# A change to a kernel

A Trainium2 kernel in raw Bass. Each change is traced through the code before it is run; then its result is given, and at the end why.

## The inputs

From the reference program:

~~~python
D_MODEL = 2048
BATCH = 1
SEQ = 256
DEPTH = 1
N_MIXERS = 4
GROUP_WIDTH = D_MODEL // N_MIXERS
N_HEADS_GLA = 4
N_HEADS_GDN = 4
N_POOL_GROUPS = 4
N_HEADS_FOX = 4
HEAD_DIM = GROUP_WIDTH // 4
GLA_KEY_DIM = HEAD_DIM // 2
GLA_GATE_RANK = 16
GLA_GATE_TAU = 16.0
GDN_CONV = 4
POOL_WINDOWS = (2, 4, 8, 16)
POOL_GROUP_DIM = GROUP_WIDTH // N_POOL_GROUPS
CHUNK = 64
FOX_BLOCK = 128
D_FF = 256 * int(math.ceil(8 * D_MODEL / 3 / 256))
FFN_CONV = 3
EPS = 1e-6
IN_SPLITS = (
    N_HEADS_GLA * GLA_KEY_DIM,
    N_HEADS_GLA * GLA_KEY_DIM,
    GROUP_WIDTH,
    GROUP_WIDTH,
    GLA_GATE_RANK,
    3 * GROUP_WIDTH,
    GROUP_WIDTH,
    N_HEADS_GDN,
    N_HEADS_GDN,
    GROUP_WIDTH,
    GROUP_WIDTH,
    GROUP_WIDTH,
    GROUP_WIDTH,
    N_HEADS_FOX,
)
IN_WIDTH = sum(IN_SPLITS)
SPLIT_IDX = tuple(sum(IN_SPLITS[:i + 1]) for i in range(len(IN_SPLITS) - 1))
HEAD_DIM_2 = 64
NSA_HEADS = 16
NSA_KV_HEADS = 2
NSA_HPG = NSA_HEADS // NSA_KV_HEADS
NEG = -1e30
def setup_inputs(seed=0):
    out = dict(first_inputs(seed))
    for name, value in second_inputs(seed + 1).items():
        if name != "x":
            out[name + "_2"] = value
    return out
def setup_inputs(seed=0):
    import zlib
    import numpy as np
    out = dict(_drawn_inputs(seed))
    spreads = {}
    factors = {'gla_w_lr': 3.4,
     'gla_b_lr': 8.0,
     'gla_norm': 4.491,
     'gdn_a_log': 6.163,
     'gdn_norm': 5.134,
     'pool_scale': 3.726,
     'fox_f_bias': 116.848,
     'ffn_conv_b': 8.0,
     'attn_norm_2': 7.218,
     'cmp_pos_k_2': 8.0,
     'sinks_2': 38.136,
     'ffn_norm_2': 41.7,
     'final_norm_2': 22.082,
     'cmp_pos_v_2': 8.0}
    for name, (base, spread) in spreads.items():
        noise = np.random.default_rng([zlib.crc32(name.encode()), seed]).standard_normal(out[name].shape)
        drawn = base * np.exp(spread * noise) if base else spread * noise
        out[name] = jnp.asarray(drawn.astype(out[name].dtype))
    for name, factor in factors.items():
        out[name] = (out[name] * factor).astype(out[name].dtype)
    return out
~~~

## The kernel

This version passes the check below. Parts that the changes do not touch are left out, as marked.

~~~python
from contextlib import ExitStack
import concourse.bass as bass
import numpy as np
from concourse import mybir
ALU = mybir.AluOpType
ACT = mybir.ActivationFunctionType
F32 = mybir.dt.float32
I32 = mybir.dt.int32
U32 = mybir.dt.uint32
X_AXIS = mybir.AxisListType.X
P = 128
T = 256
NT = T // P
# ... lines 14 to 20 left out
CH = 64
SUB = 16
SUBS = CH // SUB
# ... lines 24 to 28 left out
GLA_Q, GLA_K, GLA_V, GLA_G, GLA_LR = 0, 256, 512, 1024, 1536
GDN_QKV, GDN_G, GDN_B, GDN_A = 1552, 3088, 3600, 3604
POOL_U, FOX_Q, FOX_K, FOX_V, FOX_F, W1 = 3608, 4120, 4632, 5144, 5656, 5660
# ... lines 32 to 45 left out
VEC = {
    "norm_mix": (0, 0, 16), "norm_ffn": (0, 16, 16), "attn_norm": (0, 32, 16), "ffn_norm2": (0, 48, 16),
    "gdn_conv": (0, 64, 48), "gla_b": (0, 112, 2), "gla_norm": (0, 114, 1), "gdn_norm": (0, 115, 1), "pool_scale": (0, 116, 4),
# ... lines 49 to 54 left out
def tables():
    i = np.arange(P)
    same = (i[:, None] // CH) == (i[None, :] // CH)
# ... lines 58 to 69 left out
    row, col = i[:, None] % CH, np.arange(CH)[None, :]
    cols["gla_mask"] = (row <= col) & (row // SUB == col // SUB)
    spread = np.zeros((P, P + SUB))
    spread[:CH, SUB - 1:CH:SUB] = 1
    spread[CH:, CH + SUB - 1:P:SUB] = 1
# ... lines 75 to 78 left out
    reset[:, ::CH] = 0
# ... lines 80 to 95 left out
    at, off = {}, 0
    for name, c in cols.items():
        at[name] = (off, c.shape[1])
        off += c.shape[1]
    return at, np.concatenate([np.asarray(c, np.float32) for c in cols.values()], axis=1)
TAB_AT, TAB = tables()
# ... lines 102 to 110 stand in the diff
    "start_pe": (("bias_rows_ps", 1), ("vec_T", 1), ("mod_sum", 6), ("gate_sum", 4)),
    "late_loads": (("cmp_w_in", 16 * 6), ("wq_in", 0)),
    "start_act": (("cond", 1), ("vcols", 2), ("gate_out", 4), ("down_p1", 2), ("out2_p1", 2)),
    "seven_vec": (("down_sums", 1 + 4 * 44 + 14), ("out2_sums", 0)),
# ... lines 115 to 121 stand in the diff
    def __init__(self, eng, at, own):
        self.eng, self.at, self.own, self.n, self.turn = eng, at, own, {}, None
    def __call__(self, ins, name=None, wait=True):
        name = name or self.own
        ins.then_inc(self.at(name, 0)[0], 1)
        self.n[name] = self.n.get(name, 0) + 1
# ... lines 128 to 131 left out
        self.per, self.turn, self.before = per, i, dict(self.n)
# ... lines 133 to 138 left out
def build(nc, a, out, scratch, shifted):
    ctx = ExitStack()
    sb = lambda n, s, d=F32: ctx.enter_context(nc.sbuf_tensor(n, s, d))
    sems = {}
    def sem(name):
        name = STEP_OF[name][0] if name in STEP_OF else name
        if name not in sems:
            sems[name] = ctx.enter_context(nc.semaphore(name))
        return sems[name]
    def at(name, n):
        return sem(name), n + STEP_OF[name][1] if name in STEP_OF else n
    tab = sb("tab", [P, TAB.shape[1]])
# ... lines 151 to 155 left out
    vc = lambda name, k=0, n=1: vcols[:, VEC[name][0], VEC[name][1] + k:VEC[name][1] + k + n]
# ... lines 157 to 163 left out
    proj = sb("proj", [P, NT, W1])
# ... lines 165 to 169 left out
    flat_proj = proj[:].rearrange("p t n -> p (t n)")
    def carve(base, sizes):
        views, off = {}, 0
        for name, shape in sizes.items():
            n = int(np.prod(shape))
            v = base[:, off:off + n]
            if len(shape) == 2:
                v = v.rearrange("p (a b) -> p a b", b=shape[1])
            elif len(shape) == 3:
                v = v.rearrange("p (a b c) -> p a b c", b=shape[1], c=shape[2])
            views[name] = v
            off += n
        assert off <= base.shape[1], (off, base.shape)
# ... lines 183 to 192 left out
    mod |= carve(flat_proj[:, 3128:], {"late": (4, 2, MB)})
# ... lines 194 to 196 left out
    pair_buf = lambda n: (gla["pair"][:, 0], flat_hT[:, 0:1024], gla["pair"][:, 1], flat_hT[:, 1024:2048])[n]
    pair_view = lambda n: pair_buf(n).rearrange("p (s b t) -> p s b t", s=8, b=T // SUB)
    key_blocks = lambda t, i: proj[:, t, POOL_U + 512 * i:POOL_U + 512 * (i + 1)].rearrange("p (c m) -> p c m", c=4)
    far_scratch = proj[:, :, POOL_U + 1536:POOL_U + 1920]
    far_k = lambda i: far_scratch[:, :, 32 * i * (i - 1):32 * i * (i + 1)].rearrange("p g (c s) -> p g c s", c=4)
    far_q = proj[:, :, GLA_Q:GLA_Q + 192].rearrange("p g (c b t) -> p g c b t", c=4, b=SUBS - 1)
    gate_pairs = gates[:].rearrange("p g (q b n) -> p (g q) b n", b=2, n=NB)
    w_lr = pool["w_lr"][0:16, 0, :]
# ... lines 205 to 210 stand in the diff
    TURNS += [(GDN_QKV + 256 * j, P, 2, "vec") for j in range(6)] + [(GDN_G, P, 2, "act"), (GDN_G + 256, P, 2, "act")]
    FOX_T, POOL_T, GLA_T, GDN_T = 0, 4, 6, 11
    turn_bank = lambda g: g % 4 if g < GDN_T else 4 + g % 2
    def turn_taken(g):
        who = TURNS[g][3]
        return sem("turn_" + who), sum(t[3] == who for t in TURNS[:g + 1])
    gdn = carve(arena[:], {
        "in": (12, 260), "conv": (12, T), "gate": (4, T), "sq": (8, T), "beta": (1, 8), "z": (1, 8), "e": (1, 8), "l": (1, 8), "u1": (1, 8),
# ... lines 219 to 238 left out
    def s_blocks(lo, hi):
        first, home = [h for h in S_HOME if h[0] <= lo][-1]
        assert NB * (hi - first) <= home.shape[1]
# ... lines 242 to 280 left out
    in2_cols = lambda pos: slice(NB * IN2[pos], min(NB * IN2[pos] + NB, W2))
# ... lines 282 to 322 left out
    def _(sp):
# ... lines 324 to 387 left out
        for half in range(2):
# ... lines 389 to 445 left out
        for t in range(NT):
            for half in range(2):
                cols = slice(D // 2 * half, D // 2 * (half + 1))
# ... lines 449 to 452 left out
    def _(pool_eng):
        def mod_load(cols, j):
            pool_eng.dma_start(mod["ring"][:, j % 4], w_mod[:, 2 * j:2 * j + 2, cols]).then_inc(sem(f"mod_slot{j % 4}"), 16)
        for j in range(4):
            mod_load(slice(0, MB), j)
        pool_eng.memset(gates[:], 0.0).then_inc(sem("gates_zero"), 1)
        for j in range(4, MOD_UNITS):
            pool_eng.wait_ge(*at("mod_used", j - 3))
            mod_load(slice(0, MB), j)
        def mod_turn(i, paced):
            for j in range(MOD_UNITS):
                pool_eng.wait_ge(*at("mod_used", i * MOD_UNITS + (j - 3)))
                if paced:
                    pool_eng.wait_ge(*at("unit_used", i * 5 + (5 * j // MOD_UNITS - 8)))
                pool_eng.sem_inc(sem("pool_turn"), 1)
                mod_load(bass.ds(i * MB, MB), j)
        with pool_eng.Fori(1, SLOTS) as i:
            mod_turn(i, False)
        with pool_eng.Fori(SLOTS, 10) as i:
            mod_turn(i, True)
        plink = Chain(pool_eng, at, "pool_chain")
        pool_eng.wait_ge(*at("unit_used", SLOTS * BLK["out1"]))
        pu, pw, pw2 = pool["u"], pool["w"], pool["w2"]
        N = T + 16
        for buf in (pu, pw, pw2):
            ins = pool_eng.memset(buf[:, :, 0:16], 0.0)
            plink(ins, "pool_zero")
        g0, n0 = turn_taken(POOL_T + 1)
        pool_eng.wait_ge(g0, n0)
        plink(pool_eng.tensor_tensor(pw[:, :, 1:N], pu[:, :, 1:N], pu[:, :, 0:N - 1], ALU.add))
        plink(pool_eng.tensor_tensor(pw2[:, 1:4, 2:N], pw[:, 1:4, 2:N], pw[:, 1:4, 0:N - 2], ALU.add))
        plink(pool_eng.tensor_tensor(pw[:, 2:4, 4:N], pw2[:, 2:4, 4:N], pw2[:, 2:4, 0:N - 4], ALU.add))
        plink(pool_eng.tensor_tensor(pw2[:, 3:4, 8:N], pw[:, 3:4, 8:N], pw[:, 3:4, 0:N - 8], ALU.add))
        inv = tb("pool_inv").rearrange("p (g n) -> p g n", n=16)
        for g, win in enumerate(WINS):
            src = (pw, pw2)[g % 2]
            plink(pool_eng.tensor_tensor(src[:, g, 16:32], src[:, g, 16:32], inv[:, g, :], ALU.mult))
# ... lines 490 to 496 stand in the diff
                if n or j >= 4:
                    pool_eng.wait_ge(*at("mod_used", MOD_EARLY + n * MOD_UNITS + j - 3))
                pool_eng.dma_start(mod["late"][:, j % 4], w_mod[:, 2 * j:2 * j + 2, (10 + n) * MB:(11 + n) * MB]).then_inc(sem(f"mod_slot{j % 4}"), 16)
        def q_in(i, past):
            for k, col in enumerate((QA, QB)):
                ins = pool_eng.tensor_copy(hyb["q_in"][:, k], p2[:, :, bass.ds(i * P + (col + P * past), P)])
            ins.then_inc(sem("q_in"), 1)
        def scaled(i, past, u):
            t, br = UNITS[u]
            n = {"cmp": (7, 15)[t]}.get(br, P * (t + 1))
            pool_eng.wait_ge(*at("att_fac", at_unit(i, past, u + 1)))
            p = hyb["p"][:, u % 4, :, 0:n]
            pool_eng.tensor_tensor(p, p, hst["sum"][:, u, :].unsqueeze(2).to_broadcast([P, 2, n]), ALU.mult).then_inc(sem("att_p"), 1)
        def head_pair(i, past, more=True):
            for u in range(NU):
                scaled(i, past, u)
                if u == 0 and more:
                    pool_eng.wait_ge(*(at("att_turned", at_unit(i, past, -3)) if past else at("q_turned", 1)))
                    q_in(i, past + 1)
        pool_eng.wait_ge(*at("evac_act", EVB["in2"] + 2 + 5))
        pool_eng.wait_ge(*at("evac_vec", EVB["in2"] + 2 + 5))
        q_in(0, 0)
        head_pair(0, 0)
        with pool_eng.Fori(0, 6) as i:
            head_pair(i, 1)
        head_pair(0, 7, False)
        def gather(table, g, r, n):
            pool_eng.wait_ge(*at(f"free{n % ROWS}", n // ROWS + 1))
            pool_eng.indirect_dma_start(row_slots[n % ROWS], None, table, bass.IndirectOffsetOnAxis(expert[:, 0, TOP * g + r:TOP * g + r + 1], 0))\
                    .then_inc(sem(f"row{n % ROWS}"), 16)
        pool_eng.wait_ge(*at("experts", 1))
        for r in range(TOP):
            gather(a["peer_u_2"], 0, r, U_ROW(0, r))
        for g in range(GS):
            if g + 1 < GS:
                pool_eng.wait_ge(*at("experts", g + 2))
# ... lines 533 to 537 left out
    def _(act):
        link = Chain(act, at, "act_chain")
        act.wait_ge(*at("eps_in", 1))
        act.wait_ge(*at("c_in", 16))
        act.activation(c_col[:], c_col[:], ACT.Silu).then_inc(sem("cond"), 1)
# ... lines 543 to 566 left out
        def evac(blk, n, dst, tail, tiles=1, col0=0, scale=None):
            def one(turn, cols, b, w):
                act.wait_ge(*at("unit_used", turn + SLOTS * (blk + b + 1)))
                pair = 2 * (b % 2)
                if scale is None:
                    ins = act.copy(dst[:, 0:tiles, cols], ps[:, pair:pair + tiles, 0:w])
                else:
                    ins = act.activation(dst[:, 0, cols], ps[:, pair, 0:w], ACT.Copy, scale=scale)
# ... lines 575 to 578 left out
            if n % 2:
                one(0, slice((n - 1) * NB + col0, n * NB + col0), n - 1, NB)
            if tail:
                one(0, slice(n * NB + col0, n * NB + col0 + tail), n, tail)
# ... lines 583 to 596 left out
        for b in range(SLOTS):
            act.wait_ge(*at("unit_used", SLOTS * (SLOTS - 1) + b + 1))
            act.copy(proj[:, :, FIRST * b:FIRST * (b + 1)], ps[:, 2 * b:2 * b + 2, 0:FIRST]).then_inc(sem("evac_act"), 1)
        evac(BLK["in1"] + SLOTS, 7, proj, W1 - SLOTS * FIRST - 7 * NB, tiles=2, col0=SLOTS * FIRST)
# ... lines 601 to 625 left out
        for g in range(4):
            act.wait_ge(*at("pool_y", 1))
            act.activation(yT[:, 8 + g, :], ps[:, 5 + g // 2, T * (g % 2):T * (g % 2 + 1)], ACT.Copy, scale=vc("pool_scale", g))\
               .then_inc(sem("pool_out"), 1)
        act.wait_ge(*at("fox_out", 4))
        act.wait_ge(*at("fox_pT_out", 4))
        act_turn(act.activation(gla["q"], taken(GLA_T).rearrange("p (h t) -> p h t", h=2), ACT.Copy, scale=DK ** -0.5))
        for j in range(2):
            act_turn(act.copy(gla["gate"][:, 2 * j:2 * j + 2, :], taken(GLA_T + 2 + j).rearrange("p (h t) -> p h t", h=2)))
        log1p_exp(1, gla["e"], gla["e"])
        act.wait_ge(*at("gla_b", 1))
        act.activation(gla["z"], gla["b"], ACT.Exp).then_inc(sem("gla_eb"), 1)
        act.wait_ge(*at("gla_kd", 1))
        act.activation(gla["e"], gla["e"], ACT.Exp).then_inc(sem("gla_ekd"), 1)
        act.wait_ge(*at("far_diff", 1))
# ... lines 641 to 647 stand in the diff
                    act.wait_ge(*at("ke_turned", b + 1))
                    act.copy(gla["ke_tok"][0:CH, 4 * b:4 * b + 4, :], ps[0:CH, 5 + b, :].rearrange("p (n d) -> p n d", d=P)).then_inc(sem("ke_tok"), 1)
        act_table(SILU_TABLE)
        act.wait_ge(*turn_taken(GLA_T + 3))
        act.activation(gla["gate"], gla["gate"], ACT.Silu).then_inc(sem("gla_gate"), 1)
        act_table(EXP_AND_LOG)
# ... lines 654 to 660 left out
        head_norm(0, gla["pair"].rearrange("p a b -> p (a b)")[:, 0:1024])
        act.wait_ge(*at("mix_out", 2))
        gsm = lambda name: gdn[name][:, 0, :]
        by_tile = lambda v: v.rearrange("p (t h) -> p t h", t=NT)
        link(act.activation(gdn["decay"][:, 0, :], small[:, 8:12], ACT.Exp), "gdn_alog")
        log1p_exp(2, gdn["e"], gdn["l"])
        for j in range(2):
# ... lines 668 to 682 stand in the diff
        act_table(EXP_AND_LOG)
        act.wait_ge(*at("qk_sum", 1))
        link(act.activation(gdn["sq"].rearrange("p n t -> p (n t)"), ps[:, 4:8, :].rearrange("p a b -> p (a b)"), ACT.Ln, bias=stat[:, 30:31]), "qk_ln")
        act.activation(gdn["sq"], gdn["sq"], ACT.Exp, scale=-0.5).then_inc(sem("qk_root"), 1)
        act.wait_ge(*at("gdn_cum_out", 1))
        act.activation(gdn["ecum"], gdn["cum"], ACT.Exp).then_inc(sem("gdn_ecum"), 1)
# ... lines 689 to 692 left out
        for c2 in range(2):
            r = slice(CH * c2, CH * (c2 + 1))
# ... lines 695 to 708 left out
        for lv in range(1, len(LEVELS)):
            for j in range(2):
                act.wait_ge(*at("inv_x", 2 * lv - 1 + j))
                act.copy(flat("X")[:, NB * j:NB * (j + 1)], ps[:, 4 + j, :]).then_inc(sem("inv_x_out"), 1)
# ... lines 713 to 742 left out
        def conv_group(i):
# ... lines 744 to 750 left out
            act.activation(ffn["gate"], ffn["gate"], ACT.Silu).then_inc(sem("gate_silu"), 1)
# ... lines 752 to 758 left out
        for half in range(2):
# ... lines 760 to 817 left out
        def attended(i, past, k, u):
            act.wait_ge(*at("att_pv", at_unit(i, past, u + 2)))
            act.copy(yT[:, bass.ds(i + (past + 8 * k), 1), :], ps[:, 6 + k, 0:T].unsqueeze(1)).then_inc(sem("att_out"), 1)
# ... lines 821 to 835 left out
        for half in range(2):
# ... lines 837 to 853 left out
        def take_head(h):
# ... lines 855 to 858 left out
            pair = 4 + 2 * (h % 2)
            act.copy(peer["q"][:, h % 2], ps[:, pair:pair + 2, 0:T]).then_inc(sem("wq_out"), 1)
# ... lines 861 to 890 left out
    def _(pe):
# ... lines 892 to 974 left out
        def turn(g, banks=4):
            col, w, tiles, _ = TURNS[g]
            if g >= 4:
                pe.wait_ge(*turn_taken(g - banks))
# ... lines 979 to 997 left out
        for g in range(FOX_T, POOL_T):
            pe.wait_ge(*turn_taken(g))
# ... lines 1000 to 1026 left out
        pe.wait_ge(*at("pool_delta", 4))
# ... lines 1028 to 1034 left out
        for g in range(GLA_T, GDN_T):
            turn(g)
        pe.wait_ge(*turn_taken(GLA_T + 4))
        pe.wait_ge(*at("mixer_w_in", 32))
        pe.wait_ge(*at("fox_out", 4))
        for g in range(2):
            ins = pe.matmul(ps[:, 4, T * g:T * (g + 1)], w_lr[:, P * g:P * (g + 1)], gla["lr"][0:16, 0, :], start=True, stop=True)
# ... lines 1042 to 1064 left out
        for c in range(4):
            for g in range(2):
                ins = pe.transpose(ps[0:CH, 5 + c // 2, P * (2 * (c % 2) + g):P * (2 * (c % 2) + g + 1)], gla["ke"][:, g, CH * c:CH * (c + 1)], ident)
            if c % 2:
                ins.then_inc(sem("ke_turned"), 1)
        pe.wait_ge(*at("pool_out", 4))
        pe.wait_ge(*turn_taken(GLA_T + 2))
        pe.wait_ge(*turn_taken(GLA_T + 3))
# ... lines 1073 to 1076 left out
        pe.wait_ge(*at("far_in", 1))
        for g in range(2):
            for c in range(4):
                for i in range(1, SUBS):
                    ins = pe.matmul(ps[:, 7, T * g + CH * c + SUB * i:T * g + CH * c + SUB * (i + 1)], key_blocks(g, i - 1)[:, c, :], far_q[:, g, c, i - 1, :],
                                    start=True, stop=True, skip_group_check=True)
        ins.then_inc(sem("far_att"), 1)
        out1_ahead("decays", 2)
        for n in range(4):
# ... lines 1086 to 1092 stand in the diff
            ins.then_inc(sem("pair_used"), 1)
        pe.wait_ge(*at("gla_att", 2))
        pe.wait_ge(*at("gla_v_in", 16 * 8))
        pe.wait_ge(*at("fox_out", 4))
        for c in range(4):
            for h in range(4):
                g, r = h // 2, slice(CH * (h % 2), CH * (h % 2) + CH)
                dst = ps[:, 6 + h % 2, T * g + CH * c:T * g + CH * (c + 1)]
                ins = pe.matmul(dst, gla["v"][r, c, P * h:P * (h + 1)], gla["att"][r, g, CH * c:CH * (c + 1)],
                                start=True, stop=(c == 0), skip_group_check=True)
                if c > 0:
                    if h == 0:
                        pe.wait_ge(*at("gla_state", c))
                    ins = pe.matmul(dst, gla["state"][r, g, :], gla["qe"][r, g, CH * c:CH * (c + 1)],
                                    start=False, stop=True, skip_group_check=True)
            if c < 3:
                for g in range(2):
                    ins2 = pe.matmul(ps[:, 4, T * g:T * (g + 1)], gla["ke_tok"][0:CH, 2 * c + g, :], gla["v"][0:CH, c, T * g:T * (g + 1)],
# ... lines 1111 to 1120 left out
        head_norm(0, gla["pair"].rearrange("p a b -> p (a b)")[:, 0:1024])
        out1_ahead("decays", 6)
        pe.wait_ge(*at("o_ln", 1))
        for g in range(GDN_T, len(TURNS)):
            if g == GDN_T + 2:
# ... lines 1126 to 1128 left out
        tok = lambda n: slice(P * (n // 4), P * (n // 4 + 1))
# ... lines 1130 to 1132 left out
        for g in range(len(TURNS) - 4, len(TURNS)):
            pe.wait_ge(*turn_taken(g))
# ... lines 1135 to 1140 left out
        pe.wait_ge(*at("qk_sq", 1))
# ... lines 1142 to 1145 left out
        for g in (len(TURNS) - 4, len(TURNS) - 3, len(TURNS) - 2, len(TURNS) - 1):
            pe.wait_ge(*turn_taken(g))
# ... lines 1148 to 1150 left out
        pe.wait_ge(*at("gdn_beta", 1))
        pe.wait_ge(*at("qk_ln", 1))
        for i, name in enumerate(("cum", "beta")):
            for n in range(8):
                ins = pe.transpose(ps[:, 2 + 2 * i + n // 4, P * (n % 4):P * (n % 4 + 1)], gsm(name)[:, n:n + 1].to_broadcast([P, P]), ident)
# ... lines 1156 to 1159 left out
        for n in range(8):
            h, t = n % 4, tok(n)
            pe.matmul(ps[:, 4 + n // 4, P * h:P * (h + 1)], gdn["conv"][:, 4 + h, t], gdn["kb"][:, h, t], start=True, stop=True)
            ins = pe.matmul(ps[:, 6 + n // 4, P * h:P * (h + 1)], gdn["conv"][:, 4 + h, t], gdn["conv"][:, h, t], start=True, stop=True)
# ... lines 1164 to 1175 left out
        for lv in range(1, len(LEVELS)):
# ... lines 1177 to 1182 left out
            pe.wait_ge(*at("inv_off", lv))
            for j in range(2):
# ... lines 1185 to 1188 left out
                ins.then_inc(sem("inv_x"), 1)
            for j in range(2):
                pe.wait_ge(*at("inv_x_out", 2 * lv - 1 + j))
# ... lines 1192 to 1196 left out
                ins.then_inc(sem("inv_delta"), 1)
# ... lines 1198 to 1571 left out
    def _(vec):
        link = Chain(vec, at, "vec_chain")
# ... lines 1574 to 1635 left out
        for q in range(SLOTS):
# ... lines 1637 to 1643 left out
            if q == 0:
# ... lines 1645 to 1647 left out
                link(vec.scalar_tensor_tensor(out=bias_rows, in0=ps[0:32, 6, 0:384], scalar=-1.0, in1=tb("bias_neg")[0:32, :], op0=ALU.mult, op1=ALU.subtract), "bias_rows")
            mod_finish(q + 1, two(mod_col[:, 0:32])[:, :, ks], two(ps[:, 7, FIRST + 8 * q:FIRST + 8 * q + 8]), two(vc("b_mod1", 0, 32))[:, :, ks], vc("norm_mix", KS * q, KS))
# ... lines 1650 to 1664 left out
        link(vec.tensor_tensor(z2, proj[:, :, FOX_F:FOX_F + 4], small[:, 0:4].unsqueeze(1).to_broadcast([P, NT, 4]), ALU.add))
        link(vec.scalar_tensor_tensor(out=fox["e"], in0=fox["z"], scalar=-1.0, in1=fox["z"], op0=ALU.mult, op1=ALU.max), "abs_z")
# ... lines 1667 to 1672 left out
        link(vec.scalar_tensor_tensor(out=fox["z"], in0=fox["z"], scalar=0.0, in1=fox["l"], op0=ALU.min, op1=ALU.subtract), "fox_lf")
# ... lines 1674 to 1676 left out
        neg2 = tb("neg_tri").unsqueeze(1).to_broadcast([P, 2, P])
        for b in range(2):
            rows = ps[:, 5 + b, :].rearrange("p (h t k) -> p h t k", h=2, t=2)
            hh = slice(2 * b, 2 * b + 2)
# ... lines 1681 to 1683 left out
        for h in range(4):
            bank = (4, 7)[h % 2]
            vec.wait_ge(*at("fox_score", h + 1))
            for t in range(NT):
                r = slice((0, P)[t], (P, 3 * P)[t])
                ins = vec.scalar_tensor_tensor(out=fox["logit"][:, h, r], in0=ps[:, bank, r], scalar=fox["cum"][:, 0, 4 * t + h:4 * t + h + 1],
                                               in1=fox["decay"][:, h, r], op0=ALU.add, op1=ALU.subtract)
# ... lines 1691 to 1697 left out
        for t in range(NT):
            r = slice((0, P)[t], (P, 3 * P)[t])
            rec = fox["rec"][:, 0, 4 * t:4 * t + 4].unsqueeze(2).to_broadcast([P, 4, P * (t + 1)])
            link(vec.tensor_tensor(fox["logit"][:, :, r], fox["logit"][:, :, r], rec, ALU.mult), "fox_p")
        vec.wait_ge(*at("mod_sum", SLOTS + 1))
        link(vec.tensor_tensor(mod_col[:, 32:32 + KT], ps[:, 3, 0:KT], vc("b_mod2", 0, KT), ALU.add), "mod_cols")
# ... lines 1704 to 1706 left out
        gv = lambda name: gla[name].rearrange("p a b -> p (a b)")
        vec.wait_ge(*at("fox_pT_out", 4))
        vec_turn(vec.tensor_copy(gla["k"], taken(GLA_T + 1).rearrange("p (h t) -> p h t", h=2)))
        vec_turn(vec.tensor_copy(gla["lr"][0:16, 0, :], taken(GLA_T + 4)[0:16, 0:T]), True)
        vec.wait_ge(*at("gla_z", 1))
        for g in range(2):
            ins = vec.tensor_scalar(gla["z"][:, g, :], ps[:, 4, T * g:T * (g + 1)], vc("gla_b", g), None, ALU.add)
        link(ins, "gla_z_out")
        link(vec.scalar_tensor_tensor(out=gla["e"], in0=gla["z"], scalar=-1.0, in1=gla["z"], op0=ALU.mult, op1=ALU.max), "abs_z")
        vec.wait_ge(*at("ln_z", 2))
        link(vec.scalar_tensor_tensor(out=gla["z"], in0=gla["z"], scalar=0.0, in1=gla["e"], op0=ALU.min, op1=ALU.subtract))
        for g in range(2):
            ins = vec.tensor_tensor_scan(gla["b"][:, g, :], tb("scan_reset"), gla["z"][:, g, :], 0.0, ALU.mult, ALU.add)
        link(ins)
# ... lines 1721 to 1743 stand in the diff
            near = d[:, :, :, 0:8]
            vec.tensor_scalar(near, near, 0.0, None, ALU.min).then_inc(sem("pair_diff"), 1)
        vec.wait_ge(*at("pool_out", 4))
        pair_diff(0)
        vec.wait_ge(*at("mod_sum", SLOTS + 2))
        scale2 = mod_col[:, 32 + KT:64]
        link(vec.tensor_tensor(scale2, ps[:, 7, 0:KT], vc("b_mod2", KT, KT), ALU.add))
        link(vec.scalar_tensor_tensor(out=scale2, in0=scale2, scalar=1.0, in1=vc("norm_ffn", 0, KT), op0=ALU.add, op1=ALU.mult), "mod_cols")
        vec.wait_ge(*at("gla_eb", 1))
        vec.wait_ge(turn_taken(GLA_T)[0], turn_taken(GLA_T)[1])
        link(vec.tensor_tensor(gla["qe"], gla["q"], gla["z"], ALU.mult))
# ... lines 1755 to 1778 stand in the diff
            vec.wait_ge(*at("pair_used", 2 * g + 2))
            near, far = ps[:, 4 + g, 0:T].rearrange("p (c t) -> p c t", c=4), ps[:, 7, T * g:T * (g + 1)].rearrange("p (c t) -> p c t", c=4)
            att = gla["att"][:, g, :].rearrange("p (c t) -> p c t", c=4)
            link(vec.tensor_tensor(att, near, mask, ALU.mult))
            link(vec.tensor_tensor(att[:, :, SUB:CH], att[:, :, SUB:CH], far[:, :, SUB:CH], ALU.add), "gla_att")
        for c in range(3):
            vec.wait_ge(*at("gla_dstate", c + 1))
            for h in range(4):
                g, r = h // 2, slice(CH * (h % 2), CH * (h % 2) + CH)
                st, ds = gla["state"][r, g, :], ps[r, 4, T * g + P * (h % 2):T * g + P * (h % 2 + 1)]
                if c == 0:
                    ins = vec.tensor_copy(st, ds)
                else:
                    last = CH * c + CH - 1
                    ins = vec.scalar_tensor_tensor(out=st, in0=st, scalar=gla["z"][r, g, last:last + 1], in1=ds, op0=ALU.mult, op1=ALU.add)
            link(ins, "gla_state")
        def head_norm(m, sq, gate, norm, y0):
            vec.wait_ge(*at("o_root", m + 1))
            for j in range(2):
                y, two = yT[:, y0 + j:y0 + j + 3:2, :], lambda v: v.rearrange("p (h t) -> p h t", h=2)
                link(vec.scalar_tensor_tensor(out=y, in0=two(ps[:, 6 + j, :]), scalar=vc(norm), in1=two(sq[:, NB * j:NB * (j + 1)]), op0=ALU.mult, op1=ALU.mult))
                link(vec.tensor_tensor(y, y, gate[:, j:j + 3:2, :], ALU.mult), "mix_out")
        vec.wait_ge(*at("gla_gate", 1))
        head_norm(0, gla["pair"].rearrange("p a b -> p (a b)")[:, 0:1024], gla["gate"], "gla_norm", 0)
# ... lines 1803 to 1807 left out
        link(vec.tensor_tensor(by_tile(gsm("z")), proj[:, :, GDN_A:GDN_A + 4], small[:, 4:8].unsqueeze(1).to_broadcast([P, NT, 4]), ALU.add))
        link(vec.scalar_tensor_tensor(out=gdn["e"], in0=gdn["z"], scalar=-1.0, in1=gdn["z"], op0=ALU.mult, op1=ALU.max), "abs_z")
        for j in range(6):
            vec_turn(vec.tensor_copy(gdn["in"][:, 2 * j:2 * j + 2, 4:T + 4], taken(GDN_T + j).rearrange("p (h t) -> p h t", h=2)), j == 5)
# ... lines 1812 to 1814 left out
        link(vec.tensor_tensor(gdn["g"], gdn["e"], gdn["g"], ALU.subtract))
        link(vec.reciprocal(gdn["u1"], gdn["u1"]))
        link(vec.tensor_tensor(gdn["g"], gdn["g"], gdn["u1"], ALU.mult))
        link(vec.tensor_tensor(gdn["g"], gdn["g"], gdn["l"], ALU.add))
        link(vec.scalar_tensor_tensor(out=gdn["z"], in0=gdn["z"], scalar=0.0, in1=gdn["g"], op0=ALU.max, op1=ALU.add))
        vec.wait_ge(*at("gdn_alog", 1))
        link(vec.scalar_tensor_tensor(out=by_tile(gsm("g")), in0=by_tile(gsm("z")), scalar=-1.0,
# ... lines 1822 to 1828 stand in the diff
        def out1_part(i, units, bank, name):
            vec.wait_ge(*at("unit_used", SLOTS * BLK["out1"] + units))
            r = slice(NB * i, NB * (i + 1))
            for t in range(NT):
                ins = vec.tensor_tensor(part_y[:, t, :], ps[:, bank + t, :], gates[:, 0, r], ALU.mult)
            link(ins, name)
            link(vec.tensor_tensor(x[:, :, r], x[:, :, r], part_y, ALU.add))
# ... lines 1836 to 1840 left out
        vec.wait_ge(*at("qk_root", 1))
        q4, k4 = gdn["conv"][:, 0:4, :], gdn["conv"][:, 4:8, :]
        link(vec.scalar_tensor_tensor(out=q4, in0=q4, scalar=HD ** -0.5, in1=gdn["sq"][:, 0:4, :], op0=ALU.mult, op1=ALU.mult), "qk_norm")
        link(vec.tensor_tensor(k4, k4, gdn["sq"][:, 4:8, :], ALU.mult), "qk_norm")
        vec.wait_ge(*at("gdn_rows", 1))
        vec.wait_ge(*at("turn_act", turn_taken(len(TURNS) - 1)[1]))
# ... lines 1847 to 1849 left out
        for t in range(2):
            link(vec.tensor_tensor(gdn["kb"][:, :, P * t:P * (t + 1)], gdn["conv"][:, 4:8, P * t:P * (t + 1)],
                                   ps[:, 4 + t, :].rearrange("p (h t) -> p h t", h=4), ALU.mult), "kb_out")
        for n in range(8):
            ins = vec.tensor_scalar(gdn["dT"][:, n, :], gdn["rows"][:, n, :], gsm("cum")[:, n:n + 1], 0.0, ALU.subtract, ALU.min)
        for c2 in range(2):
            r = slice(CH * c2, CH * (c2 + 1))
            ins = vec.tensor_tensor(gdn["fac"][r, c2, :], gdn["rows"][r, :, CH * c2 + CH - 1], gsm("cum")[r, :], ALU.subtract)
        link(ins, "gdn_diff")
        vec.wait_ge(*at("gdn_ecum", 1))
        link(vec.tensor_tensor(gdn["u1"], gdn["beta"], gdn["ecum"], ALU.mult), "gdn_bg")
        vec.wait_ge(*at("gdn_dT", 1))
        wide = lambda name: tb(name).unsqueeze(1).to_broadcast([P, 8, P])
        link(vec.tensor_tensor(gdn["dT"], gdn["dT"], wide("tri_chunk"), ALU.mult))
        vec.wait_ge(*at("gdn_kk", 1))
        for j in range(2):
            r = slice(NB * j, NB * (j + 1))
# ... lines 1867 to 1871 left out
        link(vec.tensor_tensor(gdn["invT"], wide("ident"), gdn["off"], ALU.subtract), "invT_out")
# ... lines 1873 to 1877 left out
        for t in range(2):
            r = slice(P * t, P * (t + 1))
            link(vec.tensor_tensor(gdn["conv"][:, 0:4, r], gdn["conv"][:, 0:4, r], gdn["erows"][:, 4 * t:4 * t + 4, :], ALU.mult), "q_decayed")
        link(vec.tensor_tensor(gdn["off"], gdn["LT"], wide(f"level{LEVELS[1]}"), ALU.mult), "inv_off")
        for lv in range(1, len(LEVELS)):
            last = lv == len(LEVELS) - 1
            if not last:
                vec.wait_ge(*at("inv_x", 2 * lv))
                link(vec.tensor_tensor(gdn["off"], gdn["LT"], wide(f"level{LEVELS[lv + 1]}"), ALU.mult), "inv_off")
            for j in range(2):
                r = slice(NB * j, NB * (j + 1))
                vec.wait_ge(*at("inv_delta", 2 * lv - 1 + j))
                ins = vec.tensor_tensor(flat("invT")[:, r], flat("invT")[:, r], ps[:, j, :], ALU.subtract)
                if not last:
                    ins = vec.tensor_tensor(flat("inv")[:, r], flat("inv")[:, r], ps[:, 6 + j, :], ALU.subtract)
# ... lines 1893 to 1932 left out
        def weight_sums(q):
# ... lines 1934 to 1941 left out
            link(vec.tensor_tensor(w["S4"], a12, w["S2"], ALU.subtract), "w_sums", wait=False)
        def token_sums(q):
# ... lines 1944 to 1947 left out
            link(vec.tensor_tensor(to("T1"), h(0, 1), h(0, 0), ALU.subtract), "h_sums", wait=False)
            link(vec.tensor_tensor(to("T3"), h(1, 1), h(0, 1), ALU.subtract), "h_sums")
            link(vec.tensor_tensor(to("T2"), h(1, 1), to("T1"), ALU.subtract), "h_sums")
            link(vec.tensor_tensor(to("T4"), to("T2"), h(1, 0), ALU.subtract), "h_sums", wait=False)
# ... lines 1952 to 2020 left out
        def four_sums(b, t, name):
            link(vec.tensor_tensor(t[:, 0, :], b[:, 1, :], b[:, 0, :], ALU.subtract), name, wait=False)
            link(vec.tensor_tensor(t[:, 2, :], b[:, 3, :], b[:, 1, :], ALU.subtract), name)
            link(vec.tensor_tensor(t[:, 1, :], b[:, 3, :], t[:, 0, :], ALU.subtract), name)
            link(vec.tensor_tensor(t[:, 3, :], t[:, 1, :], b[:, 2, :], ALU.subtract), name, wait=False)
# ... lines 2026 to 2043 left out
        def gated(half, n):
            t = n % 2
            pair = corner[:, 1 + 2 * t:3 + 2 * t, :]
# ... lines 2047 to 2080 left out
        def twice(kinds, blocks):
            vec.wait_ge(*at("evac_act", EVB["in2"] + 2 + blocks))
# ... lines 2083 to 2183 left out
        def out2_part_sum(half, to, left, name, op=ALU.add):
# ... lines 2185 to 2339 left out
def kernel(**inputs):
# ... lines 2341 to 2344 left out
    for name, value in inputs.items():
        v = np.ascontiguousarray(value)
        shape = [n for n in v.shape if n != 1]
        if name in VECTORS:
            shape = [int(np.prod(v.shape))]
# ... lines 2350 to 2362 left out
~~~

## The check

Each version is built for the chip and then run in the instruction-level simulator with its race detector on. The run must end, and the outputs must be finite and agree with the reference within bounds. A version can fail by a data race, a semaphore race, a deadlock, NaN or inf, wrong values, a read of memory that it has not written, or a refusal by the build. The simulator fills memory that was never written with NaN and refuses most reads of bytes that still belong to an earlier tile.

## Change 1, to the kernel above

~~~diff
--- before.py
+++ after.py
@@ -102,9 +102,10 @@
 STEPS = {
     "fox_vec": (("fox_lf", 1), ("fox_cum_out", 1), ("fox_logit", 4), ("fox_max", 1), ("fox_p", 2), ("w_sums", 0)),
     "gla_vec": (("gla_z_out", 1), ("gla_b", 1), ("gla_kd", 1), ("gla_ke", 1), ("gate_conv", 0)),
+    "pool_own": (("pool_delta", 4), ("far_zero", 1), ("last_diff", 1), ("far_in", 1), ("last_pair_q", 1), ("conv_v_sum", 1)),
     "gla_act": (("gla_eb", 1), ("gla_ekd", 1), ("gla_gate", 1), ("up_p1", 0)),
     "gdn_pe": (("qk_sum", 1), ("gdn_cum", 1), ("gdn_rows", 1), ("gdn_kk", 1), ("k_turned", 1), ("v_turned", 1), ("inv_turned", 1)),
-    "gdn_act": (("gdn_alog", 1), ("conv0", 1), ("conv_silu", 1), ("qk_sq", 1), ("gdn_gate", 1), ("gdn_beta", 1), ("qk_ln", 1), ("qk_root", 1), ("gdn_ecum", 1),
+    "gdn_act": (("gdn_alog", 1), ("conv0", 1), ("conv_silu", 1), ("qk_sq", 1), ("conv_v", 1), ("gdn_gate", 1), ("gdn_beta", 1), ("qk_ln", 1), ("qk_root", 1), ("gdn_ecum", 1),
                 ("gdn_erows", 1), ("gdn_dT", 1), ("gdn_fac", 1), ("k_scaled", 1), ("inv_out", 1)),
     "gdn_vec": (("gdn_g", 1), ("conv_sum", 1), ("out1_part0", 1), ("gdn_cum_out", 1), ("out1_part1", 1), ("qk_norm", 2), ("gdn_rows_out", 1), ("kb_out", 2),
                 ("gdn_diff", 1), ("gdn_bg", 1), ("attn_out", 1), ("h_sums", 16), ("act_out", 0)),
@@ -115,7 +116,7 @@
 }
 STEPS |= {f"load{s}": ((f"mod_slot{s}", 12 * 2 * 16), (f"row{s}", 0)) for s in range(4)}
 STEPS |= {f"reuse{s}": ((name, n), (f"free{s}", 0)) for s, (name, n) in enumerate((
-    ("pair_diff", 4), ("pair_exp", 4), ("pair_q", 4), ("pair_used", 4), ("inv_off", 5), ("inv_x", 10), ("inv_x_out", 10), ("inv_delta", 10)))}
+    ("pair_diff", 3), ("pair_exp", 4), ("pair_q", 3), ("pair_used", 4), ("inv_off", 5), ("inv_x", 10), ("inv_x_out", 10), ("inv_delta", 10)))}
 STEPS |= {"reuse8": (("inv_new", 10), ("weights", 0))}
 STEP_OF = {name: (shared, sum(n for _, n in steps[:j])) for shared, steps in STEPS.items() for j, (name, _) in enumerate(steps)}
 class Chain:
@@ -205,6 +206,16 @@
     gla = carve(arena[:], {
         "q": (2, T), "k": (2, T), "gate": (4, T), "lr": (1, T), "z": (2, T), "e": (2, T), "b": (2, T), "pair": (2, 2048),
         "v": (4, 512), "att": (2, T), "qe": (2, T), "ke": (2, T), "ke_tok": (8, P), "state": (2, P)})
+    def pair(n):
+        g, half = n // 2, n % 2
+        blocks = lambda v: gla[v][:, g, :].rearrange("p (b t) -> p b t", t=SUB)
+        w = SUB - 8 * half
+        shape = [P, 8, T // SUB, w]
+        late = lambda v: blocks(v)[:, :, 8 * half:SUB].unsqueeze(1).to_broadcast(shape)
+        early = lambda v: blocks(v)[:, :, 8 * half:8 * half + 8].rearrange("p b s -> p s b").unsqueeze(3).to_broadcast(shape)
+        return pair_view(n), late, early
+    by_block = lambda v: v.rearrange("p g (c b t) -> p g c b t", c=4, b=SUBS)
+    by_chunk = lambda v: v.rearrange("p g (c t) -> p g c t", c=4)
     TURNS = [(FOX_Q, P, 2, "act"), (FOX_Q + 256, P, 2, "act"), (FOX_K, P, 2, "vec"), (FOX_K + 256, P, 2, "vec"),
              (POOL_U, P, 2, "vec"), (POOL_U + 256, P, 2, "vec"),
              (GLA_Q, P, 2, "act"), (GLA_K, P, 2, "vec"), (GLA_G, P, 2, "act"), (GLA_G + 256, P, 2, "act"), (GLA_LR, 16, 1, "vec")]
@@ -490,7 +501,36 @@
             plink(pool_eng.tensor_scalar(src[:, g, 32:N], src[:, g, 32:N], 1.0 / win, None, ALU.mult))
             plink(pool_eng.tensor_tensor(src[:, g, 16:N], src[:, g, 16:N], pu[:, g, 16:N], ALU.subtract), "pool_delta")
         pool_eng.wait_ge(*at("fox_out", 4))
-        pool_eng.memset(proj[:, :, POOL_U:POOL_U + 1536], 0.0).then_inc(sem("far_zero"), 1)
+        plink(pool_eng.memset(proj[:, :, POOL_U:POOL_U + 1536], 0.0), "far_zero")
+        pool_eng.wait_ge(*at("pool_out", 4))
+        pool_eng.wait_ge(*at("gla_b", 1))
+        d, late, early = pair(3)
+        plink(pool_eng.tensor_tensor(d, late("b"), early("b"), ALU.subtract))
+        near = d[:, :, :, 0:8]
+        plink(pool_eng.tensor_scalar(near, near, 0.0, None, ALU.min), "last_diff")
+        pool_eng.wait_ge(*at("far_exp", 1))
+        pool_eng.wait_ge(*turn_taken(GLA_T))
+        k4 = by_chunk(gla["k"])
+        for i in range(1, SUBS):
+            for h in range(2):
+                r = slice(CH * h, CH * (h + 1))
+                for g in range(2):
+                    pool_eng.tensor_tensor(key_blocks(g, i - 1)[r, :, CH * h:CH * h + SUB * i], far_k(i)[r, g], k4[r, g, :, 0:SUB * i], ALU.mult)
+        for g in range(2):
+            ins = pool_eng.tensor_tensor(far_q[:, g], far_q[:, g], by_block(gla["q"])[:, g, :, 1:SUBS, :], ALU.mult)
+        plink(ins, "far_in")
+        pool_eng.wait_ge(*at("pair_exp", 4))
+        plink(pool_eng.tensor_tensor(d, d, early("k"), ALU.mult))
+        plink(pool_eng.tensor_tensor(d, d, late("q"), ALU.mult), "last_pair_q")
+        pool_eng.wait_ge(*turn_taken(GDN_T + 5))
+        for j in range(4):
+            for i in range(8, 12):
+                taps, tap = gdn["in"][:, i, 1 + j:T + 1 + j], vc("gdn_conv", 12 * j + i)
+                if j == 0:
+                    ins = pool_eng.tensor_scalar(gdn["conv"][:, i, :], taps, tap, None, ALU.mult)
+                else:
+                    ins = pool_eng.scalar_tensor_tensor(out=gdn["conv"][:, i, :], in0=taps, scalar=tap, in1=gdn["conv"][:, i, :], op0=ALU.mult, op1=ALU.add)
+            plink(ins, "conv_v_sum" if j == 3 else None)
         pool_eng.wait_ge(*at("mix_out", 4))
         for n in range(2):
             for j in range(MOD_UNITS):
@@ -641,7 +681,7 @@
         act.activation(far_scratch, far_scratch, ACT.Exp)
         act.activation(proj[:, :, GLA_Q:GLA_Q + 192], proj[:, :, GLA_Q:GLA_Q + 192], ACT.Exp).then_inc(sem("far_exp"), 1)
         for n in range(4):
-            act.wait_ge(*at("pair_diff", n + 1))
+            act.wait_ge(*(at("pair_diff", n + 1) if n < 3 else at("last_diff", 1)))
             act.activation(pair_buf(n), pair_buf(n), ACT.Exp).then_inc(sem("pair_exp"), 1)
             if n == 1:
                 for b in range(2):
@@ -668,15 +708,17 @@
             act_turn(act.copy(gdn["gate"][:, 2 * j:2 * j + 2, :], taken(GDN_T + 6 + j).rearrange("p (h t) -> p h t", h=2)))
         g0, n0 = turn_taken(GDN_T + 5)
         act.wait_ge(g0, n0)
-        for i in range(12):
+        for i in range(8):
             ins = act.activation(gdn["conv"][:, i, :], gdn["in"][:, i, 1:T + 1], ACT.Copy, scale=vc("gdn_conv", i))
         link(ins, "conv0")
         for q in range(2):
             act.wait_ge(*at("gate_sum", q + 1))
             act.copy(gate_pairs[:, q], ps[:, 4 + 2 * q:6 + 2 * q, :]).then_inc(sem("gate_out"), 1)
         act.wait_ge(*at("conv_sum", 1))
-        link(act.activation(gdn["conv"], gdn["conv"], ACT.Silu), "conv_silu")
+        link(act.activation(gdn["conv"][:, 0:8, :], gdn["conv"][:, 0:8, :], ACT.Silu), "conv_silu")
         act.activation(gdn["sq"], gdn["conv"][:, 0:8, :], ACT.Square).then_inc(sem("qk_sq"), 1)
+        act.wait_ge(*at("conv_v_sum", 1))
+        link(act.activation(gdn["conv"][:, 8:12, :], gdn["conv"][:, 8:12, :], ACT.Silu), "conv_v")
         act.wait_ge(*turn_taken(GDN_T + 7))
         link(act.activation(gdn["gate"], gdn["gate"], ACT.Silu), "gdn_gate")
         act.activation(by_tile(gsm("beta")), proj[:, :, GDN_B:GDN_B + 4], ACT.Sigmoid).then_inc(sem("gdn_beta"), 1)
@@ -1086,7 +1128,7 @@
             g, half = n // 2, n % 2
             d = pair_view(n)
             dst = ps[:, 4 + g, 0:T].rearrange("p (b t) -> p b t", t=SUB)[:, :, 8 * half:SUB]
-            pe.wait_ge(*at("pair_q", n + 1))
+            pe.wait_ge(*(at("pair_q", n + 1) if n < 3 else at("last_pair_q", 1)))
             for s in range(8):
                 key = 8 * half + s
                 ins = pe.matmul(dst, tb("spread")[:, SUB - 1 - key:SUB - 1 - key + P], d[:, s], start=(key == 0), stop=(key == SUB - 1), skip_group_check=True)
@@ -1721,23 +1763,13 @@
         link(vec.tensor_scalar(gla["b"], gla["b"], 1.0 / 16.0, None, ALU.mult), "gla_b")
         bc = gv("b").rearrange("p (n t) -> p n t", t=CH)
         link(vec.tensor_tensor(gv("e").rearrange("p (n t) -> p n t", t=CH), bc[:, :, CH - 1:CH].to_broadcast([P, 8, CH]), bc, ALU.subtract), "gla_kd")
-        by_block = lambda v: v.rearrange("p g (c b t) -> p g c b t", c=4, b=SUBS)
-        by_chunk = lambda v: v.rearrange("p g (c t) -> p g c t", c=4)
-        b5, b4, k4 = by_block(gla["b"]), by_chunk(gla["b"]), by_chunk(gla["k"])
+        b5, b4 = by_block(gla["b"]), by_chunk(gla["b"])
         vec.wait_ge(*at("turned", GLA_T + 5))
         for g in range(2):
             vec.tensor_tensor(far_q[:, g], b5[:, g, :, 1:SUBS, :], b5[:, g, :, 0:SUBS - 1, SUB - 1:SUB].to_broadcast([P, 4, SUBS - 1, SUB]), ALU.subtract)
         for i in range(1, SUBS):
             ins = vec.tensor_tensor(far_k(i), b4[:, :, :, SUB * i - 1:SUB * i].to_broadcast([P, 2, 4, SUB * i]), b4[:, :, :, 0:SUB * i], ALU.subtract)
         link(ins, "far_diff")
-        def pair(n):
-            g, half = n // 2, n % 2
-            blocks = lambda v: gla[v][:, g, :].rearrange("p (b t) -> p b t", t=SUB)
-            w = SUB - 8 * half
-            shape = [P, 8, T // SUB, w]
-            late = lambda v: blocks(v)[:, :, 8 * half:SUB].unsqueeze(1).to_broadcast(shape)
-            early = lambda v: blocks(v)[:, :, 8 * half:8 * half + 8].rearrange("p b s -> p s b").unsqueeze(3).to_broadcast(shape)
-            return pair_view(n), late, early
         def pair_diff(n):
             d, late, early = pair(n)
             link(vec.tensor_tensor(d, late("b"), early("b"), ALU.subtract))
@@ -1755,24 +1787,12 @@
         vec.wait_ge(*at("gla_ekd", 1))
         link(vec.tensor_tensor(gla["ke"], gla["k"], gla["e"], ALU.mult), "gla_ke")
         pair_diff(1)
-        vec.wait_ge(*at("far_exp", 1))
-        vec.wait_ge(*at("far_zero", 1))
-        for i in range(1, SUBS):
-            for h in range(2):
-                r = slice(CH * h, CH * (h + 1))
-                for g in range(2):
-                    vec.tensor_tensor(key_blocks(g, i - 1)[r, :, CH * h:CH * h + SUB * i], far_k(i)[r, g], k4[r, g, :, 0:SUB * i], ALU.mult)
-        for g in range(2):
-            ins = vec.tensor_tensor(far_q[:, g], far_q[:, g], by_block(gla["q"])[:, g, :, 1:SUBS, :], ALU.mult)
-        link(ins, "far_in")
         pair_diff(2)
-        for n in range(4):
+        for n in range(3):
             d, late, early = pair(n)
             vec.wait_ge(*at("pair_exp", n + 1))
             link(vec.tensor_tensor(d, d, early("k"), ALU.mult))
             vec.tensor_tensor(d, d, late("q"), ALU.mult).then_inc(sem("pair_q"), 1)
-            if n == 0:
-                pair_diff(3)
         mask = tb("gla_mask").unsqueeze(1).to_broadcast([P, 4, CH])
         vec.wait_ge(*at("far_att", 1))
         for g in range(2):
@@ -1822,7 +1842,7 @@
                                       in1=gdn["decay"].to_broadcast([P, NT, 4]), op0=ALU.mult, op1=ALU.mult), "gdn_g")
         vec.wait_ge(*at("conv0", 1))
         for j in range(1, 4):
-            for i in range(12):
+            for i in range(8):
                 ins = vec.scalar_tensor_tensor(out=gdn["conv"][:, i, :], in0=gdn["in"][:, i, 1 + j:T + 1 + j], scalar=vc("gdn_conv", 12 * j + i),
                                                in1=gdn["conv"][:, i, :], op0=ALU.mult, op1=ALU.add)
             link(ins, "conv_sum" if j == 3 else None)
~~~

### Trace

**Step 1. Hunks in order.**
- STEPS: new shared semaphore `pool_own` (`pool_delta` 4, `far_zero`, `last_diff`, `far_in`, `last_pair_q`, `conv_v_sum` 1 each). `conv_v` goes into `gdn_act`. `pair_diff` and `pair_q` drop from 4 to 3.
- Build scope: `pair`, `by_block` and `by_chunk` move up.
- Pool: linked memset, difference 3, far products, products of pair 3, and the v convolution over `gdn["conv"][:, 8:12]`.
- ACT: the n=3 wait becomes `last_diff`; conv0 and silu cover 0:8; a new `conv_v` silu covers 8:12.
- PE: the n=3 wait becomes `last_pair_q`.
- Vector: helpers, far products, pair 3 and convolution indices 8 to 11 are removed, with the waits on `far_exp` and `far_zero`.

**Step 2. `pool_own` arithmetic.** Offsets are `pool_delta` 0, `far_zero` 4, `last_diff` 5, `far_in` 6, `last_pair_q` 7, `conv_v_sum` 8. Pool increments it four times in the window loop, then five times in listed order. Wait values are 4, 5, 6, 7, 8, 9. Each step is linked with a wait, so a later increment cannot stand in for an earlier one. PE's `at("pool_delta", 4)` still waits for 4. The intermediate links use `pool_chain`, which is separate.

**Step 3. `reuse0` and `reuse2`.** Vector now calls `pair_diff` for 0, 1, 2, giving 3 increments, and its loop `for n in range(3)` gives `pair_q` 3. The following users `free0` and `free2` start at 3, matching the table. `pair_exp` and `pair_used` still receive 4 from their four-trip loops. Nobody asks for `pair_diff` 4: both n=3 waits were changed.

**Step 4. `gdn_act` order.** ACT issues conv_silu, qk_sq, then the linked `conv_v`, then `gdn_gate`, `gdn_beta`. The table has `conv_v` between `qk_sq` and `gdn_gate`. The ACT queue is strict FIFO, and `conv_v` is inserted in the place it is issued. The counts agree.

**Step 5. Difference 3 on Pool.** Does it write `flat_hT[:, 1024:2048]` too early? It waits for `pool_out` 4 and `gla_b` 1, and earlier for `fox_out` 4. `gla_b` follows `gla_z`, hence PE's `w_lr` matmuls. The first difference on Vector uses the same `pool_out` guard. For n=3, g=1, half=1, w=8, so d is [P, 8, 16, 8]; `late` is blocks 8:16 broadcast over s and `early` is 8:16 broadcast over t. Three free dims, the same as on Vector. `near` covers all eight columns, so the clamp is complete. Every earlier tenant of those hT bytes is not printed, since the pool and fox carves are left out.

**Step 6. Far products.** Who produces each input before Pool reads it? `far_k` and `far_q` come from the two ACT exponentials; the increment is on the second and ACT is FIFO. `gla["k"]` was written by Vector before `gla_b`, on which Pool waited. `gla["q"]` is the third act turn: `turn_taken(GLA_T)`, value 3. The zeros in `key_blocks` come from Pool's own memset, now linked.
Do the Q7 cores read one another's partitions? The Trainium skill's GPSIMD page warns that consecutive Pool instructions are no barrier between cores. Slices `r` are 0:64 or 64:128 for output and both inputs, so each core reads only its own partitions. `far_in` rides on the last `far_q`; completion needs every core, and each core takes its instructions in order, so the earlier products are done.

**Step 7. Pair 3 products.** Pool waits `pair_exp` 4, incremented by ACT after the exponential of buffer 3, itself behind `last_diff`. Two linked multiplies follow, then PE's wait on 8. `k` and `q` must survive: Vector overlays them with `gdn["in"]` only after `pair_used` 4, which PE gives after `last_pair_q`. `gla["b"]` is protected likewise.

**Step 8. Deadlock trial.** Pool: fox_out, pool_out, gla_b, then `last_diff`; then far_exp, which ACT gives before its pair loop, then `far_in`. PE passes `far_in` after the ke transposes. ACT at n=1 waits `ke_turned`, needing Vector's `gla_ke`, which needs neither pair 3 nor `far_in`. ACT at n=2 needs `pair_diff` 3, which Vector issues without waiting on Pool. ACT reaches n=3, Pool gives `last_pair_q`, PE finishes, and Vector gets `far_att` and `pair_used`. Only afterwards does Pool wait for `turn_taken(GDN_T + 5)`. Late loads wait on `mix_out` 4, given by the second head norm, long after `conv_v_sum`. No cycle appears.

**Step 9. Where does conv 8:12 lie?** In arena elements, `in` is 0 to 3120 and `conv` 3120 to 6192, so 8:12 is 5168 to 6192. In gla, q 512, k 512, gate 1024, lr 256, z, e, b 512 each put `pair` at 3840 to 7936. The write lands on pair buffers 0 and 2. PE's reads of them end with `pair_used` 3, and Vector waited for 4 before reaching the GDN turns. `head_norm` uses 3840 to 4864, outside the range.

**Step 10. Convolution values.** j=0 reads columns 1:257 and scales; j=1..3 read 2:258, 3:259, 4:260 and add, with tap `12*j+i`. That is ACT's old start and Vector's old additions, same order. The wait covers the vec turn of j=5, so all `in` data. Columns 1:4 are filled in unprinted lines; ACT's conv0 also reads from column 1 under only that turn wait. The link per j follows the last of four i, each core running in order on its own partitions.

**Step 11. Readers of conv 8:12.** ACT's silu waits for `conv_v_sum`. PE waits `gdn_beta` and `qk_ln` before the transposes of `cum` and everything after, both past `conv_v`. Vector's q4 and k4 take 0:8 only. Could something overwrite `gdn["in"]` while Pool still reads? Vector after conv_sum writes `part_y`, whose placement is not printed; this remains the main hazard. The `rows` copies come after `gdn_beta`.

**Step 12. Operand rules.** All new Pool operands are SBUF, none PSUM. New on Pool are, among others, `[P,1]` scalars and `scalar_tensor_tensor`. The Trainium skill does not say that GpSimd lacks it; it lists it only in a check of start partitions, all 0 here. Legality stays open.

**Step 13. Names.** Vector's `k4` is not used between the hunk and its later assignment. `pair` in `evac` and `gated` is local to those functions. `plink(ins, None)` falls to `self.own`.

**Step 14. Weighing.** Counts, order and data flow close. The riskiest access is Pool's late read of `gdn["in"]` and write of conv 8:12; the write is closed by `pool_eng.wait_ge(*turn_taken(GDN_T + 5))`, and the results are ordered by `act.wait_ge(*at("conv_v_sum", 1))`. Residual risks are an unseen alias of `in` or hT, then a refusal of the Pool instruction. The forecast is a pass.

Verdict before the run: it passes the check (chance of passing: 73 in 100).

### Result

The version was refused by the build.

~~~text
ValueError: I-853: Engine Pool is invalid for TensorScalarPtr instruction. Must be DVE. A scalar_tensor_tensor runs only on the Vector engine (DVE), and the compiler refuses the program. Use nc.vector.scalar_tensor_tensor
  line 2380, in kernel: build(nc, views, out, scratch, shifted)
  line 463, in build: @block.gpsimd
  line 532, in _: ins = pool_eng.scalar_tensor_tensor(out=gdn["conv"][:, i, :], in0=taps, scalar=tap, in1=gdn["conv"][:, i, :], op0=ALU.mult, op1=ALU.add)
~~~

## Trying a fix

The message says that a `scalar_tensor_tensor` is a TensorScalarPtr instruction which the build accepts only on DVE. Line 532 issues it on `pool_eng`, in the v convolution that the change moved from Vector. Step 12 left this legality open. The branch for j = 0, a `tensor_scalar` with the same tap, had already been accepted. No other printed Pool line has the refused call.

To stay on Pool, the repair can multiply by the tap, then add to `conv`, with a product buffer between. `gdn["sq"]` serves: it lies at 7216 to 9264, and its GLA tenants, pair buffer 2 and `v`, end before Vector's GDN turns. ACT's Square overwrites it, so the wait on `conv_v_sum` moves before Square. This keeps the convolution on Pool and needs no new allocation.

~~~diff
--- before.py
+++ after.py
@@ -527,8 +527,9 @@
             for i in range(8, 12):
                 taps, tap = gdn["in"][:, i, 1 + j:T + 1 + j], vc("gdn_conv", 12 * j + i)
-                if j == 0:
-                    ins = pool_eng.tensor_scalar(gdn["conv"][:, i, :], taps, tap, None, ALU.mult)
-                else:
-                    ins = pool_eng.scalar_tensor_tensor(out=gdn["conv"][:, i, :], in0=taps, scalar=tap, in1=gdn["conv"][:, i, :], op0=ALU.mult, op1=ALU.add)
+                product = gdn["sq"][:, i - 8, :] if j else gdn["conv"][:, i, :]
+                ins = pool_eng.tensor_scalar(product, taps, tap, None, ALU.mult)
+            if j:
+                plink(ins)
+                ins = pool_eng.tensor_tensor(gdn["conv"][:, 8:12, :], gdn["conv"][:, 8:12, :], gdn["sq"][:, 0:4, :], ALU.add)
             plink(ins, "conv_v_sum" if j == 3 else None)
         pool_eng.wait_ge(*at("mix_out", 4))
@@ -717,6 +718,6 @@
         act.wait_ge(*at("conv_sum", 1))
         link(act.activation(gdn["conv"][:, 0:8, :], gdn["conv"][:, 0:8, :], ACT.Silu), "conv_silu")
+        act.wait_ge(*at("conv_v_sum", 1))
         act.activation(gdn["sq"], gdn["conv"][:, 0:8, :], ACT.Square).then_inc(sem("qk_sq"), 1)
-        act.wait_ge(*at("conv_v_sum", 1))
         link(act.activation(gdn["conv"][:, 8:12, :], gdn["conv"][:, 8:12, :], ACT.Silu), "conv_v")
         act.wait_ge(*turn_taken(GDN_T + 7))
~~~

Pool then uses only `tensor_scalar` and `tensor_tensor`, and links each product to its sum. `conv_v_sum` still counts one, and its earlier wait closes no cycle, since Pool's convolution needs nothing from `qk_sq`. The new risk is an unprinted user of `sq`. The older risk, a `part_y` that overlaps `gdn["in"]` while Pool reads it, may have been hidden by the refusal. A pass is more likely than not. Chance of passing: 72 in 100.

The patched version failed with a data race.

~~~text
RaceCondition: Serialization hazard (Pool instruction with Q7 core 0 reading SBUF partitions 64-79 then Pool instruction with Q7 core 4 reading SBUF partitions 64-79): the earlier instruction is Pool instruction #120 and engine Pool is only synchronized with Pool instructions through #108 when the current instruction issues; two Q7 cores both reading, or both writing, the same 16 SBUF partitions at the same time can corrupt data and hang the Pool engine (seen on trn2 hardware). Make the Pool engine wait for the earlier instruction's completion before it issues the current one.
Earlier instruction:
I-838 :  PL TensorTensor out=[dt.float32@proj_set+734836:[[11320, 64], [128, 4], [1, 48]]] in=[dt.float32@proj_set+735476:[[11320, 64], [1, 192]], dt.float32@arena_set+819968:[[12800, 64], [64, 4], [1, 48]]] op=AluOpType.mult 
Current instruction:
[cut]
~~~

### A second try, on top of the first

The run shows the first fault gone: the build is over, and the check now stops at an earlier Pool instruction, a fault that the refusal hid. The named earlier instruction, #120, writes 48 columns (`SUB * i` for i = 3) in each of four chunks, over 64 partitions. The three loops issue 12 products, #109 to #120, after the linked clamp at #108. The last has h = 1, so it starts at partition 64, and core 0 reads 64-79. The current instruction is cut off. By order it is the first `far_q` product, which starts at partition 0, so core 4 reads 64-79.

Step 6 fixed each core to its own partitions, but cores count from the operand's start. Pool must wait for the last half product before `far_q`. Between h = 0 and h = 1 the same cores work in order. No other printed Pool compute instruction starts off partition 0.

~~~diff
--- before.py
+++ after.py
@@ -516,5 +516,6 @@
                 r = slice(CH * h, CH * (h + 1))
                 for g in range(2):
-                    pool_eng.tensor_tensor(key_blocks(g, i - 1)[r, :, CH * h:CH * h + SUB * i], far_k(i)[r, g], k4[r, g, :, 0:SUB * i], ALU.mult)
+                    ins = pool_eng.tensor_tensor(key_blocks(g, i - 1)[r, :, CH * h:CH * h + SUB * i], far_k(i)[r, g], k4[r, g, :, 0:SUB * i], ALU.mult)
+        plink(ins)
         for g in range(2):
             ins = pool_eng.tensor_tensor(far_q[:, g], far_q[:, g], by_block(gla["q"])[:, g, :, 1:SUBS, :], ALU.mult)
~~~

The link makes Pool wait for product #120 on `pool_chain`. Each core completes its products in order, so the earlier eleven are also done before `far_q` is issued. The counts of `pool_own` stay as they are, and the wait needs no other engine, so it closes no cycle. The check has not yet reached the convolution: an unprinted tenant of `sq`, or a `part_y` over `gdn["in"]`, could still race there. A pass is somewhat more likely than not. Chance of passing: 70 in 100.

The patched version passed the check.

The run confirms that both patches together pass the check; it was not made on a chip. They cure both faults and keep the moved work on Pool. What is given up is the overlap of ACT's Square with that convolution. "Pool then uses only `tensor_scalar` and `tensor_tensor`" holds for the convolution; Pool also issues `memset` and `tensor_copy`. Taking `sq` as free rested partly on left-out lines. No other printed place needs mending.

## Why change 1 failed

The rule that decides the refusal comes from the build's message: a `scalar_tensor_tensor` runs only on the Vector engine. No semaphore count or ordering enters into it. Before the change the same fused step stood in the Vector block over `range(12)`, and its engine made it legal.

A second fault stood behind the refusal. In a Pool compute instruction the Q7 cores are counted from the operand's start partition. Two different cores that both read, or both write, the same 16 partitions must therefore be separated by a wait that covers the earlier instruction or by an explicit drain. The change issued the far products on half the partitions, then the `far_q` products on all of them, with no such wait between. Before the change both stood on Vector, which has no Q7 cores, so the rule did not touch them.

On a chip. The build refuses this version, so no program exists and nothing reaches a chip.

The trace in hindsight. Step 12 went wrong. It named "`[P,1]` scalars and `scalar_tensor_tensor`" as new on Pool, wrote "Legality stays open", and step 14 still ranked a refusal behind unseen aliases. The printed code gave a warning: every printed `scalar_tensor_tensor` of the passing kernel is on `vec`, while Pool's compute there is `memset`, `tensor_copy`, `tensor_tensor` and `tensor_scalar`. That does not prove illegality, but a build refusal precedes any race. The `[P,1]` tap itself was harmless: the patched version keeps it in a `tensor_scalar`.

Step 6 asked the right question and answered it falsely with "each core reads only its own partitions". Partition 64 belongs to core 4 in the memset and to core 0 in the r = 64:128 products. The linked memset and the later linked instructions order that first switch. The switch back, from the last half product to `far_q`, had no link. Step 6's last sentence is sound for those who wait on `far_in`, but that wait comes after the two kinds of product have met. Step 14's "Counts, order and data flow close" is false for the order, because that switch was left open.

To carry over. When work moves from the Vector engine to Pool, list each instruction type that Pool did not already issue in the passing kernel and settle its legality first. A `scalar_tensor_tensor` is refused there, while a multiply as a `tensor_scalar` with a `[P, 1]` scalar followed by an add as a `tensor_tensor`, as in this convolution, builds. Then list the start partition of each moved operand and of the Pool operands around it. Where different cores would both read, or both write, the same 16 partitions in two instructions that no wait separates, make Pool wait for the earlier one.
